# A change to a kernel

A Trainium2 kernel in raw Bass. Each change is traced through the code before it is run; then its result is given, and at the end why.

## The inputs

From the reference program:

~~~python
D_MODEL = 1024
BATCH = 1
SEQ = 256
DEPTH = 1
D_MIX = D_MODEL
ATTN_HEADS = 8
ATTN_HD = 64
ATTN_W = ATTN_HEADS * ATTN_HD
MOBA_BLOCK = 256
MOBA_TOPK = 3
Q_BLOCK = 128
REC_HEADS = 4
REC_DK = 128
REC_DV = 128
REC_W = REC_HEADS * REC_DK
REC_VW = REC_HEADS * REC_DV
REC_CHUNK = 64
PEER_HEADS = 8
PEER_NKEYS = 128
PEER_N = PEER_NKEYS * PEER_NKEYS
PEER_DKEY = 256
PEER_TOPK = 16
PEER_TOKEN_BLOCK = 128
NORM_EPS = 1e-6
IN_WIDTHS = [ATTN_W, ATTN_W, ATTN_W, REC_W, REC_W, REC_VW, REC_VW]
IN_COLS = sum(IN_WIDTHS)
IN_SPLITS = [int(c) for c in np.cumsum(IN_WIDTHS)[:-1]]
DEPTH_2 = 2
CHUNK = 64
HEAD_DIM = 64
CONV_WIDTH = D_MODEL // 2
LRU_WIDTH = D_MODEL // 2
CONV_GROUPS = CONV_WIDTH // HEAD_DIM
LRU_HEADS = LRU_WIDTH // HEAD_DIM
SHORT_CONV_K = 3
LRU_CONV_K = 4
RG_C = 8.0
SB_HEADS = D_MODEL // HEAD_DIM
D_FF = ((8 * D_MODEL // 3 + 255) // 256) * 256
N_MOD = 6
EPS = 1e-6
_drawn_inputs = setup_inputs
def setup_inputs(seed=0):
    out = dict(first_inputs(seed))
    for name, value in second_inputs(seed + 1).items():
        if name != "x":
            out[name + "_2"] = value
    return out
def setup_inputs(seed=0):
    import zlib
    import numpy as np
    out = dict(_drawn_inputs(seed))
    spreads = {}
    factors = {'norm2_g': 4.53,
     'l0_mix_norm_2': 5.714,
     'l0_conv_b_b_2': 64.0,
     'l0_rg_a_b_2': 200.0,
     'l0_rg_x_b_2': 200.0,
     'l0_ffn_norm_2': 43.364,
     'l1_mix_norm_2': 200.0,
     'l1_q_norm_2': 200.0,
     'l1_k_norm_2': 200.0,
     'l1_ffn_norm_2': 53.483}
    for name, (base, spread) in spreads.items():
        noise = np.random.default_rng([zlib.crc32(name.encode()), seed]).standard_normal(out[name].shape)
        drawn = base * np.exp(spread * noise) if base else spread * noise
        out[name] = __import__('jax').numpy.asarray(drawn.astype(out[name].dtype))
    for name, factor in factors.items():
        out[name] = (out[name] * factor).astype(out[name].dtype)
    return out
~~~

## The kernel

This version passes the check below. Parts that the changes do not touch are left out, as marked.

~~~python
from contextlib import ExitStack
import numpy as np
import concourse.bass as bass
from concourse import mybir
F32 = mybir.dt.float32
F32R = mybir.dt.float32r
I32 = mybir.dt.int32
U32 = mybir.dt.uint32
ALU = mybir.AluOpType
ACT = mybir.ActivationFunctionType
AX = mybir.AxisListType
P = 128
D = 1024
T = 256
KT = D // P
# ... lines 16 to 20 left out
FF = 2816
FU = FF // P
LH, LW = 4, 512
# ... lines 24 to 43 stand in the diff
COL = {}
_at = 0
for _name, _n in COLS:
# ... lines 47 to 52 left out
def build(nc, xT, cols_d, w_d, alibi_d, masks_d, ident_d, tri_d, blk_d, sbmask_d, iota_d, subk_d, rg_d,
          u_d, v_d, out):
    with ExitStack() as ctx:
        def sb(name, shape, dt=F32):
            return ctx.enter_context(nc.sbuf_tensor(name, shape, dt))
        def sem(name):
            return ctx.enter_context(nc.semaphore(name))
        psum = ctx.enter_context(nc.psum_tensor("psum", [P, 8 * 512], F32))
        bank = [psum[:, 512 * i:512 * i + 512] for i in range(8)]
# ... lines 62 to 68 stand in the diff
        lnv = sb("lnv", [P, T])
        cols = sb("cols", [P, NCOLS])
        ones = sb("ones", [P, P])
        ident = sb("ident", [P, P])
        mcol = sb("mcol", [P, 96])
        gain = sb("gain", [P, 4, 8])
# ... lines 75 to 81 stand in the diff
        def place(base, items, on=arena):
            at, arena = base, on
            for name, shape, *dt in items:
                n = int(np.prod(shape))
                v = arena[:, at:at + n]
                if dt:
                    v = v.bitcast(dt[0])
                if len(shape) == 2:
                    v = v.rearrange("p (a b) -> p a b", b=shape[1])
                elif len(shape) == 3:
                    v = v.rearrange("p (a b c) -> p a b c", b=shape[1], c=shape[2])
                S[name] = v
                at += n
            assert at <= on.shape[1], (at, items[0][0])
            return at
        place(0, [("qf", (4, 256)), ("fT", (4, 256)), ("lf", (4, 256)), ("kk", (4, 256)), ("cum", (4, 256)),
                  ("D0", (4, 256)), ("D1", (4, 256)), ("K0", (4, 256)), ("K1", (4, 256)),
                  ("Q0", (4, 256)), ("Q1", (4, 256)), ("irow", (2, 512)), ("grow", (2, 512)),
                  ("qa", (4, 256)), ("ka", (4, 256)), ("va", (2, 512)), ("STd", (4, 2, 128)), ("ST01", (4, 128)),
# ... lines 101 to 115 stand in the diff
        second = sb("second", [P, 12544])
        for n, shape in [(f"{n}{i}", [P, 256]) for i in (0, 1) for n in ("fh", "fl")] + \
                        [("yh", [P, KT, T]), ("yl", [P, KT, T]), ("xl", [P, KT, T])] + \
                        [(f"{n}{i}", [P, 2048]) for i in (0, 1) for n in ("whi", "wlo")] + \
                        [(f"{n}{i}", [P, 1024]) for i in (0, 1) for n in ("dhi", "dlo")]:
            tensor = sb(n, shape)
            S[n] = tensor[:, :, :] if len(shape) == 3 else tensor[:, :]
        xl = S["xl"]
        place(0, [("rxp", (4, 259)), ("gg", (4, 256)), ("ac", (4, 256)), ("prod", (4, 258)), ("xr", (4, 256)),
# ... lines 125 to 134 left out
        def r32(ap):
            return ap.bitcast(F32R)
        def col(name, i=0, n=1):
            return cols[:, COL[name][0] + i:COL[name][0] + i + n]
        x_in = sem("x_in")
        const_in = sem("const_in")
        peer_in = sem("peer_in")
        late_in = sem("late_in")
        landed = [sem(f"landed{i}") for i in range(RING)]
        unit_done = sem("unit_done")
        unit_out = [sem(f"unit_out{i}") for i in range(2)]
        ffn_used = sem("ffn_used")
        ffn_silu = sem("ffn_silu")
        bank_full = sem("bank_full")
        norm_sq, norm_sum, norm_rs, norm_out = (sem(n) for n in (
            "norm_sq", "norm_sum", "norm_rs", "norm_out"))
        h_new = sem("h_new")
        dve_seq, act_seq, pool_seq = sem("dve_seq"), sem("act_seq"), sem("pool_seq")
        hg_f, hg_lf, hg_kk, hg_cum, hg_d, hg_e, hg_kq, hg_ps, hg_st = (sem(n) for n in (
            "hg_f", "hg_lf", "hg_kk", "hg_cum", "hg_d", "hg_e", "hg_kq", "hg_ps", "hg_st"))
        rec_o, rec_ss, rec_var, rec_rs, rec_row, rec_t, rec_cat = (sem(n) for n in (
            "rec_o", "rec_ss", "rec_var", "rec_rs", "rec_row", "rec_t", "rec_cat"))
        at_s, at_l, at_mx, at_p, at_pn, at_t, at_pt, at_o, at_cat = (sem(n) for n in (
            "at_s", "at_l", "at_mx", "at_p", "at_pn", "at_t", "at_pt", "at_o", "at_cat"))
        hn_t, sc_ps, sc_in, idx_ready, sc_sub, gate_e, act_gelu, wts_ready, acc_ready, po_t = (
            sem(n) for n in ("hn_t", "sc_ps", "sc_in", "idx_ready", "sc_sub", "gate_e",
# ... lines 161 to 168 stand in the diff
        cat0_full, cat0_hi, z_lo = sem("cat0_full"), sem("cat0_hi"), sem("z_lo")
        w_hi, w_lo, d_hi, d_lo, x_hi, x_lo, f_full, f_hi, f_lo = (sem(n) for n in (
            "w_hi", "w_lo", "d_hi", "d_lo", "x_hi", "x_lo", "f_full", "f_hi", "f_lo"))
        qk_sq, qk_sum, qk_ln, qk_rs, qk_ready, z_ps, z_ln, z_sp, z_ls, z_lk, z_af, z_arg, z_w, z_wm, z_o, z_out = (sem(n) for n in (
            "qk_sq", "qk_sum", "qk_ln", "qk_rs", "qk_ready", "z_ps", "z_ln", "z_sp", "z_ls", "z_lk", "z_af", "z_arg", "z_w", "z_wm",
            "z_o", "z_out"))
        stored = sem("stored")
        class Order:
            def __init__(self, eng, s):
                self.eng, self.s, self.n = eng, s, 0
            def mark(self, ins):
                ins.then_inc(self.s, 1)
                self.n += 1
                return self.n
            def wait(self, n=None):
                self.eng.wait_ge(self.s, self.n if n is None else n)
        H_MIX, H_PEER, H_F, H_L0, H_FFN0, H_L1, H_FINAL = 4, 8, 16, 24, 32, 40, 48
        def wait_unit_out(eng, g, it=0):
            for name, base, per in (("outproj", 0, 1), ("l0out", H_F, 2), ("l1out", H_FFN0, 2)):
                if UNIT0[name] <= g < UNIT0[name] + UNITS[name]:
                    eng.wait_ge(h_new, base + per * (g - UNIT0[name] + 1))
                    return
            for f in (0, 1):
                j = g - UNIT0[f"ffn{f}"]
                if 0 <= j < FU:
                    eng.wait_ge(f_full, it * 4 + (FU * f + j + 1))
                    return
            joined = sum(1 for n in ("outproj", "l0out", "ffn0", "l1out") for j in range(UNITS[n])
                         if UNIT0[n] + j <= g and (UNIT0[n] + j) % 2 == g % 2)
            eng.wait_ge(unit_out[g % 2], it * 2 + (g // 2 + 1 - joined))
        def down_done(f, j):
            return (FU - 1) * f + j + 1
        def looped(eng, lo, hi, body):
            n = (hi - lo) // 4
            with eng.Fori(0, n) as it:
                for u in range(4):
                    body(it * 4 + (lo + u), lo + u, it)
            for j in range(lo + 4 * n, hi):
                body(j, j, 0)
        PO_BANK = [6, 7, 1, 2]
        def flat(ap):
            return ap.rearrange("p a b -> p (a b)")
        block = ctx.enter_context(nc.Block())
# ... lines 212 to 218 stand in the diff
                    return
                if b >= SPLIT0:
                    for f, k in (("ffn0", 0), ("ffn1", 1)):
                        if UNIT0[f] <= b < UNIT0[f] + FU:
                            sp.wait_ge(d_lo, it * 4 + (b - UNIT0[f] + 1 + FU * k))
# ... lines 224 to 241 stand in the diff
                    load(0, g0 + j, w_d[name][j])
                def body(j, u, it):
                    wait_slot(g0 + u, it)
                    load(0, g0 + u, w_d[name][j])
                if n > 4:
                    looped(sp, 4, n, body)
            sp.wait_ge(h_new, H_FINAL)
            sp.dma_start(out, hT[:, :, :]).then_inc(stored, 16)
            sp.wait_ge(stored, 16)
        @block.gpsimd
        def _(pool):
            seq = Order(pool, pool_seq)
            g = nc.gpsimd
            g.memset(ones[:, :], 1.0).then_inc(x_in, 16)
# ... lines 256 to 260 left out
            seq.wait()
            pool.wait_ge(hg_f, 4)
            g.tensor_scalar(flat(S["kk"]), flat(S["fT"]), -1.0, 1.0, ALU.mult, ALU.add).then_inc(hg_kk, 1)
            pool.wait_ge(hg_kk, 1)
            for i, b in enumerate(LEVELS):
# ... lines 266 to 276 left out
                g.tensor_tensor(kd[:, :, 0, :], kk[:, :, 0, :], E[:, :, 0, :], ALU.mult).then_inc(hg_kq, 1)
                g.tensor_tensor(qd[:, :, 1, :], qf[:, :, 1, :], E[:, :, 1, :], ALU.mult).then_inc(hg_kq, 1)
            pool.wait_ge(h_new, H_MIX)
            g.dma_start(S["subk"], subk_d).then_inc(peer_in, 16)
            g.dma_start(S["iota"], iota_d).then_inc(peer_in, 16)
            for ph in range(4):
# ... lines 283 to 287 left out
                for k in range(SLOTS):
                    n = ph * SLOTS + k
                    if n >= GRING and n % 2 == 0:
                        pool.wait_ge(rows_used, n - GRING + 2)
                    g.indirect_dma_start(S["rows"][:, n % GRING, :], None, table,
                                         bass.IndirectOffsetOnAxis(S["idx"][:, tt, k:k + 1], 0)
                                         ).then_inc(row_in[n % GRING], 16)
            pool.wait_ge(h_new, H_F)
# ... lines 296 to 299 left out
            g.tensor_tensor(flat(S["ix"]), flat(S["iT"]), flat(S["xr"]), ALU.mult).then_inc(lru_ix, 1)
# ... lines 301 to 305 left out
            for h in range(SBH):
# ... lines 307 to 309 left out
                g.tensor_tensor(w, w, m, ALU.mult).then_inc(z_wm, 1)
        @block.scalar
        def _(act):
# ... lines 313 to 316 left out
            def norm(n, need_h, xn_free=None, shift=None):
                if n not in (0, 3):
                    load_log_exp()
                if need_h and shift is None:
                    act.wait_ge(h_new, need_h)
                for k in range(KT):
                    if shift is not None:
                        act.wait_ge(h_new, need_h - KT + k + 1)
                    a.activation(sq[:, k, :], hT[:, k, :], ACT.Square).then_inc(norm_sq, 1)
                act.wait_ge(norm_sum, n + 1)
                seq.mark(a.activation(lnv[:, :], NORM[:, 0:T], ACT.Ln, scale=1.0 / D, bias=col("eps")))
                seq.wait()
                a.activation(rstd[:, :], lnv[:, :], ACT.Exp, scale=-0.5).then_inc(norm_rs, 1)
                if shift is not None:
                    for k in range(KT):
                        act.wait_ge(norm_out, 8 * (n - 1) + k + 1)
                        if k == 0:
                            act.wait_ge(unit_done, xn_free)
                        a.activation(r32(xh[:, k, :]), sq[:, k, :], ACT.Identity, bias=shift[:, k:k + 1]
                                     ).then_inc(x_hi, 1)
            def split(g, it=0):
# ... lines 338 to 349 stand in the diff
            load_log_exp()
            act.wait_ge(x_in, 48)
            norm(0, 0)
            a.activation(silc[:, :], col("c", 0, 8), ACT.Silu).then_inc(silc_ready, 1)
# ... lines 354 to 357 left out
            act.wait_ge(lam_a, 1)
            a.activation(small[:, 8:12], small[:, 4:8], ACT.Sigmoid).then_inc(lam_b, 1)
# ... lines 360 to 373 left out
            def at_copy(i):
# ... lines 375 to 377 left out
                a.activation(flat(S[f"PT{i % 2}"]), bank[5][:, :], ACT.Copy).then_inc(at_pt, 1)
# ... lines 379 to 401 left out
            seq.mark(a.activation(S["osm"][:, 40:48], S["osm"][:, 32:40], ACT.Ln, scale=1.0 / P, bias=col("eps")))
            seq.wait()
            a.activation(S["osm"][:, 48:56], S["osm"][:, 40:48], ACT.Exp, scale=-0.5).then_inc(rec_rs, 1)
            for tt in range(TT):
                act.wait_ge(rec_t, tt + 1)
                for h in range(RH):
                    a.activation(S["cat"][:, 4 + h, tt * P:(tt + 1) * P], bank[4 + tt][:, h * P:(h + 1) * P],
                                 ACT.Copy, scale=col("recg", h)).then_inc(rec_cat, 1)
# ... lines 410 to 429 stand in the diff
            act.wait_ge(lam_a, 2)
            seq.mark(a.activation(small[:, 24:28], small[:, 20:24], ACT.Exp, scale=-1.0))
            seq.wait()
            a.activation(small[:, 28:32], small[:, 24:28], ACT.Ln, bias=col("one")).then_inc(lam_b, 1)
            for tt in range(TT):
                act.wait_ge(rows_used, SLOTS * (2 * tt + 1))
                if tt:
                    act.wait_ge(wts_ready, 1)
                a.activation(S["gel"], S["act"][:, tt, :], ACT.Gelu).then_inc(act_gelu, 1)
# ... lines 439 to 445 stand in the diff
                act.wait_ge(unit_done, G0 + j + 1)
                a.activation(S["rxp"][:, 2 * j:2 * j + 2, 3:259],
                             bank[(G0 + j) % 2][:, :].rearrange("p (a t) -> p a t", a=2), ACT.Copy
                             ).then_inc(unit_out[(G0 + j) % 2], 1)
# ... lines 450 to 456 left out
            for b in range(8):
                act.wait_ge(rg_ps, b // 2 + 1)
                dst = S["rT"] if b < 4 else S["iT"]
                a.activation(dst[:, b % 4, :], bank[2 + b // 2][:, 256 * (b % 2):256 * (b % 2) + 256], ACT.Sigmoid,
                             bias=col("ba" if b < 4 else "bx", b % 4)).then_inc(rg_sig, 1)
# ... lines 462 to 473 left out
            a.activation(flat(S["l2"]), flat(S["tT"]), ACT.Ln, bias=col("one")).then_inc(lru_l, 1)
# ... lines 475 to 491 left out
            def silu(f):
                G0 = UNIT0[f"ffn{f}"]
                n0 = FU * f
                def hidden(j, u, it):
                    act.wait_ge(unit_done, it * 4 + (G0 + u + 1))
# ... lines 497 to 502 left out
                    a.activation(r32(S[f"fh{u % 2}"]), S[f"fa{u % 2}"], ACT.Copy).then_inc(f_hi, 1)
# ... lines 504 to 541 left out
            def z_first(h):
# ... lines 543 to 545 left out
                seq.wait()
                seq.mark(a.activation(S[f"ez{b}"], S[f"az{b}"], ACT.Exp, scale=-1.0))
                seq.wait()
                if h >= 2:
                    act.wait_ge(z_sp, h - 1)
                a.activation(S[f"lz{b}"], S[f"ez{b}"], ACT.Ln, bias=col("one")).then_inc(z_ln, 1)
# ... lines 552 to 556 left out
            def z_copy(pr):
                act.wait_ge(z_o, 2 * pr + 2)
                a.activation(r32(S["oTh"][:, pr, :]), bank[6 + pr % 2][:, 0:256], ACT.Copy).then_inc(z_out, 1)
# ... lines 560 to 573 left out
        def _(dve):
            v = nc.vector
            seq = Order(dve, dve_seq)
            def norm(n, gains, dst):
                dve.wait_ge(norm_rs, n + 1)
                for k in range(KT):
                    ins = v.scalar_tensor_tensor(dst[:, k, :], hT[:, k, :], gains[:, k:k + 1], rstd[:, :],
                                                 ALU.mult, ALU.mult)
                    ins.then_inc(h_new if dst is hT else norm_out, 1)
            def norm_split(n, gains, shift):
                dve.wait_ge(norm_sum, n + 1)
                norm(n, gains, sq)
                for k in range(KT):
                    dve.wait_ge(x_hi, 8 * (n - 3) + k + 1)
                    v.scalar_tensor_tensor(r32(xl[:, k, :]), sq[:, k, :], shift[:, k:k + 1], xh[:, k, :],
# ... lines 589 to 601 stand in the diff
            dve.wait_ge(x_in, 48)
            v.tensor_tensor(small[:, 4:8], col("lb", 0, 4), col("lb", 4, 4), ALU.subtract).then_inc(lam_a, 1)
            v.tensor_scalar(small[:, 16:20], col("lam", 0, 4), -1.0, None, ALU.mult).then_inc(dve_seq, 1)
            seq.n += 1
# ... lines 606 to 611 stand in the diff
            wait_unit_out(dve, 2)
            wait_unit_out(dve, 3)
            for h in range(RH):
                v.tensor_scalar(S["fT"][:, h, :], S["fT"][:, h, :], small[:, 12 + h:13 + h], small[:, 8 + h:9 + h],
                                ALU.mult, ALU.add).then_inc(hg_f, 1)
            seq.mark(v.memset(flat(S["D1"]), 1.0))
            seq.wait()
# ... lines 619 to 645 left out
            def at_logits(i):
# ... lines 647 to 650 left out
                v.tensor_tensor(S[f"L{b}"], bank[4][:, :], S["alibi"][:, i, :], ALU.add).then_inc(at_l, 1)
# ... lines 652 to 657 left out
                seq.wait()
                v.tensor_scalar(m, m, -1.0, None, ALU.mult).then_inc(at_mx, 1)
            def at_norm(i):
# ... lines 661 to 666 left out
                seq.wait()
                for h in range(nh):
                    p = S[f"P{b}"][:, h * w:(h + 1) * w]
                    v.tensor_scalar(p, p, s[:, h:h + 1], None, ALU.mult).then_inc(at_pn, 1)
# ... lines 671 to 682 left out
            for u in range(4, 14):
                if u in (6, 7):
                    read_unit(u, flat(S["ka"][:, 2 * (u - 6):2 * (u - 6) + 2, :]))
                if u in (8, 9, 10, 11):
                    c = u % 2
                    dst = S["va"] if u < 10 else S["irow"]
                    dve.wait_ge(unit_done, u + 1)
                    v.tensor_copy(dst[:, :, 256 * c:256 * c + 256],
                                  bank[u % 2][:, :].rearrange("p (a n) -> p a n", a=2)).then_inc(unit_out[u % 2], 1)
                if 0 <= u - 12 < 6:
                    at_store(u - 12)
# ... lines 694 to 699 stand in the diff
                    dve.wait_ge(hg_ps, 9)
                    dve.wait_ge(hg_st, 15)
                    for c in range(2):
                        o = S["STd"][:, 2 * c:2 * c + 2, :, :].rearrange("p a b t -> p (a b) t")
# ... lines 704 to 716 stand in the diff
            dve.wait_ge(rec_rs, 1)
            wait_unit_out(dve, 12)
            wait_unit_out(dve, 13)
            for tt in range(TT):
                o = S[f"orow{tt}"]
                r = S["osm"][:, 48 + 4 * tt:52 + 4 * tt].unsqueeze(2).broadcast_to([P, RH, P])
                seq.mark(v.tensor_tensor(o, bank[2 + tt][:, :].rearrange("p (h e) -> p h e", h=RH), r, ALU.mult))
                seq.wait()
# ... lines 725 to 734 stand in the diff
                seq.mark(last)
                seq.wait()
                for i in range(n):
# ... lines 738 to 740 left out
                seq.wait()
# ... lines 742 to 744 left out
                seq.wait()
# ... lines 746 to 749 left out
            for tt in range(TT):
# ... lines 751 to 753 left out
                seq.wait()
# ... lines 755 to 759 left out
                seq.wait()
                seq.mark(top16(S["cand"], S["cand2"], S["sc"], S["pos"], PH))
                seq.wait()
                seq.mark(v.tensor_scalar(S["posa"], flat(S["pos"]), 4, None, ALU.logical_shift_right))
                seq.mark(v.tensor_scalar(S["posb"], flat(S["pos"]), 15, None, ALU.bitwise_and))
                seq.wait()
                seq.mark(v.tensor_copy(S["fa"], S["posa"]))
                seq.mark(v.tensor_copy(S["fb"], S["posb"]))
                seq.wait()
                f4 = S["if16"].rearrange("p (h c) i -> p h c i", c=2)
                oh = S["oh"]
                for c, (f, e) in enumerate(((S["fa"], S["e1"]), (S["fb"], S["e2"]))):
                    seq.mark(v.tensor_tensor(oh, f.unsqueeze(2).broadcast_to([P, SLOTS, 16]),
                                             S["iota"].unsqueeze(1).broadcast_to([P, SLOTS, 16]), ALU.is_equal))
                    seq.wait()
# ... lines 775 to 777 left out
                    seq.wait()
                    seq.mark(v.tensor_reduce(e, oh, AX.X, ALU.add))
                    seq.wait()
                seq.mark(v.scalar_tensor_tensor(S["e1"], S["e1"], float(NK), S["e2"], ALU.mult, ALU.add))
                seq.wait()
                v.tensor_copy(S["idx"][:, tt, :], S["e1"]).then_inc(idx_ready, 1)
# ... lines 784 to 787 left out
            for ph in range(4):
                tt = ph // 2
                for k in range(SLOTS):
                    n = ph * SLOTS + k
                    row = S["rows"][:, n % GRING, :]
                    dve.wait_ge(row_in[n % GRING], 16 * (n // GRING + 1))
# ... lines 794 to 798 left out
                    if k < 2:
                        v.tensor_scalar(vacc[k], row, w, None, ALU.mult).then_inc(rows_used, 1)
# ... lines 801 to 804 left out
                if ph % 2 == 0:
# ... lines 806 to 808 left out
                    seq.mark(v.tensor_reduce(t8, g3, AX.X, ALU.add))
                    seq.wait()
                    seq.mark(v.reciprocal(t8, t8))
                    seq.wait()
                    seq.mark(v.tensor_tensor(g3, g3, t8.unsqueeze(2).broadcast_to([P, PH, 16]), ALU.mult))
                    seq.wait()
                    dve.wait_ge(act_gelu, tt + 1)
# ... lines 816 to 828 stand in the diff
                    seq.wait()
                    v.tensor_tensor(S["acc"][:, tt, :], vacc[1], S["acc"][:, tt, :], ALU.add).then_inc(acc_ready, 1)
                    dve.wait_ge(acc_ready, tt + 1)
            dve.wait_ge(lam_b, 2)
            seq.mark(v.scalar_tensor_tensor(small[:, 40:44], small[:, 16:20], 0.0, small[:, 28:32], ALU.max, ALU.add))
            seq.wait()
            seq.mark(v.tensor_scalar(small[:, 32:36], small[:, 40:44], 8.0, None, ALU.mult))
            seq.mark(v.tensor_scalar(small[:, 36:40], small[:, 40:44], -8.0, None, ALU.mult))
# ... lines 837 to 847 left out
            dve.wait_ge(h_new, H_F)
            dve.wait_ge(mcol_ready, 4)
# ... lines 850 to 856 left out
            for k in range(4):
                for b in range(LH):
                    src = S["rxp"][:, b, k:k + T]
# ... lines 860 to 868 left out
                if k < 3:
                    seq.wait()
# ... lines 871 to 874 left out
            for j in (6, 7):
                dve.wait_ge(unit_done, G0 + j + 1)
                wait_unit_out(dve, G0 + j - 2)
                c = 2 * (j - 6)
                v.tensor_tensor(S["prod"][:, c:c + 2, 2:258],
                                bank[(G0 + j) % 2][:, :].rearrange("p (a t) -> p a t", a=2),
                                S["ac"][:, c:c + 2, :], ALU.mult).then_inc(unit_out[(G0 + j) % 2], 1)
# ... lines 882 to 886 left out
            for k in range(3):
                for b in range(4):
                    src = S["prod"][:, b, k:k + T]
# ... lines 890 to 895 left out
                seq.wait()
            dve.wait_ge(lru_l, 2)
            v.tensor_tensor(flat(S["l1"]), flat(S["l1"]), flat(S["l2"]), ALU.subtract).then_inc(lru_d, 1)
            for j in (8, 9):
                dve.wait_ge(unit_done, G0 + j + 1)
                c = 2 * (j - 8)
                v.tensor_tensor(flat(S["cv"][:, c:c + 2, :]), bank[(G0 + j) % 2][:, :],
                                flat(S["cv"][:, c:c + 2, :]), ALU.mult).then_inc(unit_out[(G0 + j) % 2], 1)
# ... lines 904 to 907 left out
            seq.wait()
# ... lines 909 to 911 left out
            seq.wait()
# ... lines 913 to 929 left out
            def swiglu(f, m0):
                G0 = UNIT0[f"ffn{f}"]
                def hidden(j, u, it):
# ... lines 933 to 939 left out
                    v.tensor_tensor(r32(fl), fa, fh, ALU.subtract).then_inc(f_lo, 1)
# ... lines 941 to 968 left out
            for i in range(8):
                dst = flat((S["qT"] if i < 4 else S["kT"])[:, 2 * (i % 4):2 * (i % 4) + 2, :])
                dve.wait_ge(qk_rs, i + 1)
                v.scalar_tensor_tensor(dst, dst, small[:, 44:45] if i < 4 else col("kn"), S["rsh"][:, i, :],
                                       ALU.mult, ALU.mult).then_inc(qk_ready, 1)
# ... lines 974 to 976 left out
            def z_first(h):
# ... lines 978 to 980 left out
                v.scalar_tensor_tensor(S[f"sp{b}"], z, 0.0, S[f"lz{b}"], ALU.max, ALU.add).then_inc(z_sp, 1)
# ... lines 982 to 985 left out
                v.tensor_tensor(S[f"lk{b}"], S[f"sp{b}"], S["sbmask"][:, 0, :], ALU.mult).then_inc(z_lk, 1)
                v.scalar_tensor_tensor(S[f"ls{b}"], z, 1.0, S[f"sp{b}"], ALU.mult, ALU.subtract).then_inc(z_ls, 1)
            def z_second(h):
# ... lines 989 to 991 left out
                v.tensor_tensor(S[f"ls{b}"], S[f"ls{b}"], bank[4 + b][:, 0:384], ALU.add).then_inc(z_arg, 1)
# ... lines 993 to 1008 left out
        def _(pe):
            t = nc.tensor
            def norm(n):
                for k in range(KT):
                    pe.wait_ge(norm_sq, 8 * n + k + 1)
                    ins = t.matmul(NORM[:, 0:T], ones[:, :], sq[:, k, :], start=(k == 0), stop=(k == KT - 1))
                ins.then_inc(norm_sum, 1)
            def unit_start(g, it=0, regs=False):
                pe.wait_ge(landed[g % RING], it * 16 + 16 * (g // RING + 1))
# ... lines 1018 to 1024 stand in the diff
                            pe.wait_ge(ready[0], ready[1] + k + 1)
                        ins = t.matmul(bank[g % 2][:, b * T:(b + 1) * T], w[:, b, k, :], src[:, k, :],
# ... lines 1027 to 1033 stand in the diff
                                       src[:, k, tt * P:(tt + 1) * P], w[:, :, k, :],
                                       start=(k == 0), stop=(k == KT - 1))
                ins.then_inc(unit_done, 1)
            THREE = ((0, 0), (0, 1), (1, 0))
            def split_features(g, hi, lo, ready=None):
                pe.wait_ge(w_lo, g - SPLIT0 + 1)
                wait_unit_out(pe, g - 2)
                w = [S[f"{n}{g % 2}"].rearrange("p (b k c) -> p b k c", b=2, k=KT) for n in ("whi", "wlo")]
# ... lines 1042 to 1049 left out
                ins.then_inc(unit_done, 1)
            def split_rows(g, hi, lo):
                pe.wait_ge(w_lo, g - SPLIT0 + 1)
# ... lines 1053 to 1060 left out
                ins.then_inc(unit_done, 1)
            pe.wait_ge(x_in, 48)
            norm(0)
            def level(i):
# ... lines 1065 to 1072 left out
                for h in range(RH):
# ... lines 1074 to 1077 left out
                    for tt in range(TT):
                        at = (2 * (h % 2) + tt) * P
# ... lines 1080 to 1105 left out
            def at_out(i):
# ... lines 1107 to 1114 left out
                for c in range(2 if i < 4 else 4):
                    h = at_head(i, c)
                    for kt in range(2 if i < 4 else 1):
# ... lines 1118 to 1129 stand in the diff
                    pe.wait_ge(const_in, 48)
                if 0 <= u - 10 < 6:
                    at_transpose(u - 10)
                if 0 <= u - 8 < 6:
# ... lines 1134 to 1143 stand in the diff
            for tt in range(TT):
                for h in range(RH):
                    o = bank[2 + tt][:, h * P:(h + 1) * P]
# ... lines 1147 to 1161 left out
            pe.wait_ge(at_cat, 6)
            pe.wait_ge(rec_cat, 8)
            for j in range(4):
# ... lines 1165 to 1177 stand in the diff
                ins.then_inc(hn_t, 1)
            wait_unit_out(pe, UNIT0["peerq"] + 6)
            wait_unit_out(pe, UNIT0["peerq"] + 7)
            pe.wait_ge(peer_in, 32)
            for q in range(8):
                tt = q // 4
                if q >= 2:
                    pe.wait_ge(sc_in, q - 1)
                for c in range(4):
                    hc = 4 * (q % 4) + c
# ... lines 1188 to 1217 stand in the diff
                if q == 0:
                    pe.wait_ge(rows_used, 3 * SLOTS)
                for k in range(4):
                    at = (4 * half + k) * P
                    ins = t.transpose(bank[PO_BANK[q]][:, k * P:(k + 1) * P], S["acc"][:, tt, at:at + P], ident[:, :])
                ins.then_inc(po_t, 1)
            norm(2)
            norm(3)
# ... lines 1226 to 1242 left out
            def swiglu(f):
                G0 = UNIT0[f"ffn{f}"]
                def gate_up(j, u, it):
                    g = G0 + u
                    pe.wait_ge(w_lo, it * 4 + (g - SPLIT0 + 1))
# ... lines 1248 to 1260 left out
                    ins.then_inc(unit_done, 1)
# ... lines 1262 to 1277 left out
                def both(j, u, it):
                    gate_up(j, u, it)
                    down(j - 1, u - 1, it)
# ... lines 1281 to 1354 left out
def layout(I):
# ... lines 1356 to 1358 left out
    w["outproj"] = tiles(I["w_out"][0])
    w["peerq"] = tiles(I["peer_wq"][0])
    ada = [I[f"l{i}_ada_w_2"].reshape(8, 128, 16, 384).transpose(2, 1, 0, 3).reshape(16, 128, 3072) for i in (0, 1)]
    w["ada"] = np.concatenate(ada, axis=0)
    w["l0in"] = tiles(I["l0_w_in_2"])[[8, 9, 6, 7, 2, 3, 4, 5, 0, 1]]
    w["l0out"] = tiles(I["l0_w_out_2"])
    w["ffn0"] = ffn_tiles(*(I[f"l0_ffn_w_{n}_2"] for n in ("gate", "up", "down")))
    w["qkv"] = tiles(I["l1_w_qkv_2"])
    w["l1out"] = tiles(I["l1_w_out_2"])
    w["ffn1"] = ffn_tiles(*(I[f"l1_ffn_w_{n}_2"] for n in ("gate", "up", "down")))
# ... lines 1369 to 1404 left out
    before = (s < t).astype(np.float32)
# ... lines 1406 to 1422 left out
    build(nc, w_d=weights, out=out, **aps)
    r = _run(nc, [arrays], core_ids=[0])
    return np.ascontiguousarray(r.results[0]["out"].transpose(1, 0, 2).reshape(1024, 256).T[None])
~~~

## The check

Each version is built for the chip and then run in the instruction-level simulator with its race detector on. The run must end, and the outputs must be finite and agree with the reference within bounds. A version can fail by a data race, a semaphore race, a deadlock, NaN or inf, wrong values, a read of memory that it has not written, or a refusal by the build. The simulator fills memory that was never written with NaN and refuses most reads of bytes that still belong to an earlier tile.

## Change 1, to the kernel above

~~~diff
--- before.py
+++ after.py
@@ -24,20 +24,26 @@
 SBH = 16
 EPS = 1e-6
 NEG = -1e30
-LAYERS = [("inproj", 14), ("outproj", 4), ("peerq", 8), ("ada", 32), ("l0in", 10), ("l0out", 4),
+LAYERS = [("inproj", 14), ("outproj", 4), ("peerq", 8), ("l0in", 10), ("l0out", 4),
           ("ffn0", FU), ("qkv", 12), ("l1out", 4), ("ffn1", FU)]
 UNIT0, UNITS = {}, {}
 _at = 0
 for _name, _n in LAYERS:
     UNIT0[_name], UNITS[_name] = _at, _n
     _at += _n
-UNIT_COLS = {"ada": 3072, "ffn0": 3072, "ffn1": 3072}
 RING = 4
 RING_COLS = 3072
 ADA_COLS = 384
+ADA_UNITS = 32
+ADA_HALF = 4 * ADA_COLS
+ADA_RING = 5
+ADA_AT = {3: 6, **{g: 3 for g in range(4, 13)}, 13: 6, **{g: 2 for g in range(14, 19)}, **{g: 3 for g in range(19, 24)}}
+ADA_DONE = {g: sum(n for at, n in ADA_AT.items() if at <= g) for g in range(-1, 27)}
+ADA_EARLY = {4: 6, 5: 8, 6: 10, 7: 11}
+assert ADA_DONE[26] == 2 * ADA_UNITS
 GRING = 12
 SPLIT0 = UNIT0["l0in"]
-MCOL_AT = 4 * 512
+MCOL_AT = 7 * 512 + 256
 COLS = [("norm1", 8), ("norm2", 8), ("normf", 8), ("lb", 8), ("recg", 4), ("c", 8), ("adab", 96),
         ("mix0", 8), ("ffng0", 8), ("mix1", 8), ("ffng1", 8), ("wa", 12), ("wb", 16), ("bb", 4),
         ("ba", 4), ("bx", 4), ("lam", 4), ("qn", 1), ("kn", 1), ("one", 1), ("eps", 1)]
@@ -62,7 +68,10 @@
         xrow = [psum[:, 1024:2048], psum[:, 3072:4096]]
         vacc = [psum[:, 1024:2048], psum[:, 2048:3072]]
         NORM = bank[7]
-        ring = sb("ring", [P, RING, RING_COLS])
+        ring = sb("ring", [P, RING * RING_COLS])
+        def slot(g, lo, hi):
+            base = (g % RING) * (2048 if g < SPLIT0 else RING_COLS)
+            return ring[:, base + lo:base + hi]
         hT = sb("hT", [P, KT, T])
         sq = sb("sq", [P, KT, T])
         rstd = sb("rstd", [P, T])
@@ -75,7 +84,7 @@
         silc = sb("silc", [P, 8])
         small = sb("small", [P, 64])
         S = {}
-        ARENA = 32000
+        ARENA = 33536
         first = ExitStack()
         xn = first.enter_context(nc.sbuf_tensor("xn", [P, KT, T], F32))
         arena = first.enter_context(nc.sbuf_tensor("arena", [P, ARENA], F32))
@@ -101,15 +110,19 @@
                   ("L0", (512,)), ("L1", (512,)), ("P0", (512,)), ("P1", (512,)), ("PT0", (4, 128)), ("PT1", (4, 128)),
                   ("alibi", (6, 512)), ("masks", (7, 128), I32), ("osq", (4, 128)), ("orow0", (4, 128)),
                   ("orow1", (4, 128)), ("osm", (64,)), ("cat", (8, 256))])
-        place(0, [("qpT", (16, 256))])
-        place(0, [("acc", (2, 1024)), ("rows", (GRING, 1024)),
-                  ("idx", (2, 128), I32), ("gates", (2, 128)), ("act", (2, 128)), ("gel", (128,)),
+        place(0, [("acc", (2, 1024))])
+        place(0, [("qpT", (16, 256)), ("idx", (2, 128), I32), ("gates", (2, 128)), ("act", (2, 128)), ("gel", (128,)),
                   ("wts", (2, 128)), ("tiny", (64,)),
-                  ("mrow", (2, 384)), ("s0", (16, 128)), ("s1", (16, 128)), ("s2", (16, 128)),
+                  ("s0", (16, 128)), ("s1", (16, 128)), ("s2", (16, 128)),
                   ("v16", (16, 16)), ("i16", (16, 16), U32), ("if16", (16, 16)), ("cand", (8, 256)),
                   ("cand2", (8, 256)), ("sc", (8, 16)), ("pos", (8, 16), U32), ("posa", (128,), U32),
                   ("posb", (128,), U32), ("fa", (128,)), ("fb", (128,)), ("e1", (128,)),
-                  ("e2", (128,)), ("subk", (16, 128)), ("iota", (16,))])
+                  ("e2", (128,)), ("subk", (16, 128)), ("iota", (16,)),
+                  ("rows", (GRING, 1024))])
+        ADA_TOP = ARENA - 3 * ADA_HALF
+        ada_slot = [ring[:, RING * 2048 + ADA_HALF * i:RING * 2048 + ADA_HALF * (i + 1)] for i in range(2)] + \
+                   [arena[:, ADA_TOP + ADA_HALF * i:ADA_TOP + ADA_HALF * (i + 1)] for i in range(3)]
+        ada_acc = [ring[:, 11264 + ADA_COLS * i:11264 + ADA_COLS * (i + 1)] for i in range(2)]
         S["oh"] = S["s2"].rearrange("p a b -> p (a b)").rearrange("p (a b) -> p a b", b=16)
         first.close()
         xh = sb("xh", [P, KT, T])
@@ -161,8 +174,9 @@
                              "act_gelu", "wts_ready", "acc_ready", "po_t"))
         row_in = [sem(f"row_in{i}") for i in range(GRING)]
         rows_used = sem("rows_used")
-        silc_ready, mrow_ready, mcol_ps, mcol_ready, lam_a, lam_b = (sem(n) for n in (
-            "silc_ready", "mrow_ready", "mcol_ps", "mcol_ready", "lam_a", "lam_b"))
+        silc_ready, ada_mac, mcol_ps, mcol_ready, lam_a, lam_b = (sem(n) for n in (
+            "silc_ready", "ada_mac", "mcol_ps", "mcol_ready", "lam_a", "lam_b"))
+        ada_in = [sem(f"ada_in{i}") for i in range(ADA_RING)]
         xr_ready, rg_ps, rg_sig, lru_t, lru_c, lru_l, lru_d, lru_s, lru_ix, cat0_ready, ac_ready = (sem(n) for n in (
             "xr_ready", "rg_ps", "rg_sig", "lru_t", "lru_c", "lru_l", "lru_d", "lru_s", "lru_ix", "cat0_ready",
             "ac_ready"))
@@ -212,7 +226,17 @@
         @block.sync
         def _(sp):
             def load(u, g, src, it=0):
-                sp.dma_start(ring[:, g % RING, 0:src.shape[-1]], src).then_inc(landed[g % RING], 16)
+                sp.dma_start(slot(g, 0, src.shape[-1]), src).then_inc(landed[g % RING], 16)
+            ada_next = [0]
+            def load_ada(upto):
+                while ada_next[0] < min(upto, 2 * ADA_UNITS):
+                    i = ada_next[0]
+                    if i >= ADA_RING:
+                        sp.wait_ge(ada_mac, 4 * (i - ADA_RING + 1))
+                    sp.dma_start(ada_slot[i % ADA_RING],
+                                 w_d["ada"][i // 2][:, ADA_HALF * (i % 2):ADA_HALF * (i % 2) + ADA_HALF]
+                                 ).then_inc(ada_in[i % ADA_RING], 16)
+                    ada_next[0] += 1
             def wait_slot(g, it=0):
                 b = g - RING
                 if b < 0:
@@ -224,18 +248,26 @@
                             return
                     sp.wait_ge(w_lo, it * 4 + (b - SPLIT0 + 1))
                     return
+                if g >= SPLIT0:
+                    return
                 sp.wait_ge(unit_done, it * 4 + (b + 1))
             sp.dma_start(cols[:, :], cols_d).then_inc(x_in, 16)
             sp.dma_start(hT[:, :, :], xT).then_inc(x_in, 16)
-            for j in range(UNITS["inproj"]):
-                wait_slot(j)
-                load(0, j, w_d["inproj"][j])
-            for name in ("outproj", "peerq"):
+            for name in ("inproj", "outproj", "peerq"):
                 g0 = UNIT0[name]
                 for j in range(UNITS[name]):
-                    wait_slot(g0 + j)
-                    load(0, g0 + j, w_d[name][j])
-            for name in ("ada", "l0in", "l0out", "ffn0", "qkv", "l1out", "ffn1"):
+                    g = g0 + j
+                    wait_slot(g)
+                    load(0, g, w_d[name][j])
+                    if g == 3:
+                        load_ada(ADA_RING)
+                    if g >= 4:
+                        load_ada(ADA_EARLY[g] if g in ADA_EARLY else ADA_DONE[g - 5] + ADA_RING)
+            load_ada(2 * ADA_UNITS)
+            sp.wait_ge(unit_done, SPLIT0)
+            sp.wait_ge(ada_mac, 8 * ADA_UNITS)
+            sp.wait_ge(mcol_ps, ADA_UNITS)
+            for name in ("l0in", "l0out", "ffn0", "qkv", "l1out", "ffn1"):
                 g0, n = UNIT0[name], UNITS[name]
                 for j in range(4):
                     wait_slot(g0 + j)
@@ -338,12 +370,12 @@
                 act.wait_ge(landed[g % RING], it * 16 + 16 * (g // RING + 1))
                 if g >= SPLIT0 + 2:
                     act.wait_ge(unit_done, it * 4 + (g - 1))
-                a.activation(r32(S[f"whi{g % 2}"]), ring[:, g % RING, 0:2048], ACT.Copy).then_inc(w_hi, 1)
+                a.activation(r32(S[f"whi{g % 2}"]), slot(g, 0, 2048), ACT.Copy).then_inc(w_hi, 1)
             def split_down(f, j, it=0):
                 g = UNIT0[f"ffn{f}"] + j
                 if j >= 2:
                     act.wait_ge(ffn_used, it * 4 + down_done(f, j - 2))
-                a.activation(r32(S[f"dhi{j % 2}"]), ring[:, g % RING, 2048:3072], ACT.Copy).then_inc(d_hi, 1)
+                a.activation(r32(S[f"dhi{j % 2}"]), slot(g, 2048, 3072), ACT.Copy).then_inc(d_hi, 1)
             def read_unit(g, fn, dst, **kw):
                 act.wait_ge(unit_done, g + 1)
                 a.activation(dst, bank[g % 2][:, :], fn, **kw).then_inc(unit_out[g % 2], 1)
@@ -410,20 +442,10 @@
             norm(1, H_MIX)
             for j in range(8):
                 read_unit(UNIT0["peerq"] + j, ACT.Copy, flat(S["qpT"][:, 2 * j:2 * j + 2, :]))
-            G0 = UNIT0["ada"]
-            def ada_row(j, u, it):
-                act.wait_ge(unit_done, it * 4 + (G0 + u + 1))
-                if not isinstance(j, int) or j >= 2:
-                    act.wait_ge(mcol_ps, it * 4 + (u - 1))
-                a.activation(S["mrow"][0:1, u % 2, :], bank[(G0 + u) % 2][0:1, 0:ADA_COLS], ACT.Copy
-                             ).then_inc(unit_out[(G0 + u) % 2], 1)
             for q in range(8):
                 act.wait_ge(sc_ps, q + 1)
                 a.activation(flat(S[f"s{q // 4}"][:, 4 * (q % 4):4 * (q % 4) + 4, :]), bank[4 + q % 2],
                              ACT.Copy).then_inc(sc_in, 1)
-            for j in range(4):
-                ada_row(j, j, 0)
-            looped(act, 4, 32, ada_row)
             for tt in range(TT):
                 act.wait_ge(sc_sub, tt + 1)
                 a.activation(S["gates"][:, tt, :], S["gates"][:, tt, :], ACT.Exp).then_inc(gate_e, 1)
@@ -439,7 +461,7 @@
             norm(2, H_PEER)
             split(SPLIT0)
             split(SPLIT0 + 1)
-            norm(3, H_F, UNIT0["ada"], shift=mcol[:, 0:8])
+            norm(3, H_F, UNIT0["l0in"], shift=mcol[:, 0:8])
             G0 = UNIT0["l0in"]
             act.wait_ge(h_new, H_F)
             for j in range(2):
@@ -589,13 +611,32 @@
                                            ALU.add, ALU.subtract).then_inc(x_lo, 1)
             def split(g, it=0):
                 dve.wait_ge(w_hi, it * 4 + (g - SPLIT0 + 1))
-                v.tensor_tensor(r32(S[f"wlo{g % 2}"]), ring[:, g % RING, 0:2048], S[f"whi{g % 2}"],
+                v.tensor_tensor(r32(S[f"wlo{g % 2}"]), slot(g, 0, 2048), S[f"whi{g % 2}"],
                                 ALU.subtract).then_inc(w_lo, 1)
             def split_down(f, j, it=0):
                 g, n = UNIT0[f"ffn{f}"] + j, FU * f + j
                 dve.wait_ge(d_hi, it * 4 + (n + 1))
-                v.tensor_tensor(r32(S[f"dlo{j % 2}"]), ring[:, g % RING, 2048:3072], S[f"dhi{j % 2}"],
+                v.tensor_tensor(r32(S[f"dlo{j % 2}"]), slot(g, 2048, 3072), S[f"dhi{j % 2}"],
                                 ALU.subtract).then_inc(d_lo, 1)
+            ada_next = [0]
+            def ada_halves(n):
+                for i in range(ada_next[0], ada_next[0] + n):
+                    m, w, acc = i // 2, ada_slot[i % ADA_RING], ada_acc[i // 2 % 2]
+                    dve.wait_ge(ada_in[i % ADA_RING], 16 * (i // ADA_RING + 1))
+                    if i == 0:
+                        dve.wait_ge(silc_ready, 1)
+                    if i % 2 == 0 and m >= 2:
+                        dve.wait_ge(mcol_ps, m - 1)
+                    for j in range(4):
+                        k = 4 * (i % 2) + j
+                        wk = w[:, ADA_COLS * j:ADA_COLS * (j + 1)]
+                        if k == 0:
+                            v.tensor_scalar(acc, wk, silc[:, k:k + 1], None, ALU.mult).then_inc(ada_mac, 1)
+                        else:
+                            dve.wait_ge(ada_mac, 8 * m + k)
+                            v.scalar_tensor_tensor(acc, wk, silc[:, k:k + 1], acc, ALU.mult, ALU.add
+                                                   ).then_inc(ada_mac, 1)
+                ada_next[0] += n
             def read_unit(g, dst):
                 dve.wait_ge(unit_done, g + 1)
                 v.tensor_copy(dst, bank[g % 2][:, :]).then_inc(unit_out[g % 2], 1)
@@ -606,6 +647,7 @@
             seq.wait()
             v.tensor_tensor(small[:, 20:24], small[:, 16:20], col("lam", 0, 4), ALU.max).then_inc(lam_a, 1)
             norm(0, col("norm1", 0, 8), xn)
+            ada_halves(ADA_AT[3])
             dve.wait_ge(lam_b, 1)
             seq.mark(v.tensor_scalar(small[:, 12:16], small[:, 8:12], -1.0, 1.0, ALU.mult, ALU.add))
             seq.wait()
@@ -694,6 +736,7 @@
                 i = u - 4
                 if i < 7:
                     level_diff(i + 1)
+                ada_halves(1)
                 if i < 8:
                     level_keep(i)
                 if i == 8:
@@ -704,13 +747,18 @@
                         m = ident[:, :].bitcast(I32).unsqueeze(1).broadcast_to([P, 4, P])
                         v.copy_predicated(o, m, bank[2 + c][:, :].rearrange("p (a t) -> p a t", a=4)
                                           ).then_inc(hg_st, 1)
+                ada_halves(1)
                 if 0 <= u - 8 < 6:
                     at_logits(u - 8)
                 if 0 <= u - 9 < 6:
                     at_norm(u - 9)
+                ada_halves(1)
+            ada_halves(2)
             at_norm(5)
             for i in (2, 3, 4, 5):
                 at_store(i)
+                if i == 3:
+                    ada_halves(1)
             for tt in range(TT):
                 dve.wait_ge(rec_ss, tt + 1)
                 v.tensor_reduce(S["osm"][:, 32 + 4 * tt:36 + 4 * tt], S["osq"], AX.X, ALU.add).then_inc(rec_var, 1)
@@ -725,10 +773,19 @@
                 v.tensor_tensor(flat(o), flat(o), S["grow"][:, tt, :], ALU.mult).then_inc(rec_row, 1)
             for j in range(4):
                 g = UNIT0["outproj"] + j
+                ada_halves(ADA_AT[g])
                 dve.wait_ge(unit_done, g + 1)
                 h2 = flat(hT[:, 2 * j:2 * j + 2, :])
                 v.tensor_tensor(h2, bank[g % 2][:, :], h2, ALU.add).then_inc(h_new, 1)
             norm(1, col("norm2", 0, 8), xn)
+            for g in range(UNIT0["peerq"], UNIT0["peerq"] + 6):
+                ada_halves(ADA_AT[g])
+            dve.wait_ge(mcol_ps, ADA_UNITS)
+            seq.mark(v.tensor_tensor(mcol[:, :], psum[:, MCOL_AT:MCOL_AT + 96], col("adab", 0, 96), ALU.add))
+            seq.wait()
+            for i, (n, c) in enumerate((("mix0", 8), ("ffng0", 32), ("mix1", 56), ("ffng1", 80))):
+                v.scalar_tensor_tensor(gain[:, i, :], mcol[:, c:c + 8], 1.0, col(n, 0, 8), ALU.add, ALU.mult
+                                       ).then_inc(mcol_ready, 1)
             def top16(vals, work, top, pos, n):
                 for i in range(n):
                     last = v.max(top[:, i, 0:8], vals[:, i, :])
@@ -816,13 +873,6 @@
                     v.tensor_tensor(S["wts"][:, tt, :], S["gel"], S["gates"][:, tt, :], ALU.mult
                                     ).then_inc(wts_ready, 1)
                     dve.wait_ge(wts_ready, tt + 1)
-                    if ph == 0:
-                        dve.wait_ge(mcol_ps, 32)
-                        seq.mark(v.tensor_tensor(mcol[:, :], psum[:, MCOL_AT:MCOL_AT + 96], col("adab", 0, 96), ALU.add))
-                        seq.wait()
-                        for i, (n, c) in enumerate((("mix0", 8), ("ffng0", 32), ("mix1", 56), ("ffng1", 80))):
-                            v.scalar_tensor_tensor(gain[:, i, :], mcol[:, c:c + 8], 1.0, col(n, 0, 8), ALU.add, ALU.mult
-                                                   ).then_inc(mcol_ready, 1)
                 else:
                     dve.wait_ge(rows_used, SLOTS * (ph + 1))
                     seq.mark(v.tensor_copy(S["acc"][:, tt, :], vacc[0]))
@@ -1018,7 +1068,7 @@
                 if g >= 2:
                     wait_unit_out(pe, g - 2, it)
             def features(g, src, ready=None):
-                w = ring[:, g % RING, 0:2048].rearrange("p (b k c) -> p b k c", b=2, k=KT)
+                w = slot(g, 0, 2048).rearrange("p (b k c) -> p b k c", b=2, k=KT)
                 for b in range(2):
                     for k in range(KT):
                         if ready is not None and b == 0:
@@ -1027,7 +1077,7 @@
                                        start=(k == 0), stop=(k == KT - 1))
                 ins.then_inc(unit_done, 1)
             def rows(g, src):
-                w = ring[:, g % RING, 0:2048].rearrange("p (b k c) -> p b k c", b=2, k=KT)
+                w = slot(g, 0, 2048).rearrange("p (b k c) -> p b k c", b=2, k=KT)
                 for tt in range(TT):
                     for k in range(KT):
                         ins = t.matmul(bank[g % 2][:, tt * 256:tt * 256 + 256].rearrange("p (b c) -> p b c", b=2),
@@ -1118,12 +1168,23 @@
                         ins = t.matmul(bank[6][p0:p0 + 64, c * P:(c + 1) * P], S["va"][:, kt, h * HD:(h + 1) * HD],
                                        pt[:, 2 * c + kt if i < 4 else c, :], start=(kt == 0), stop=(i >= 4 or kt == 1))
                 ins.then_inc(at_o, 1)
+            ada_next = [0]
+            def ada_columns(g, units=None):
+                for m in range(ada_next[0], ADA_DONE[g] // 2 if units is None else units):
+                    pe.wait_ge(ada_mac, 8 * m + 8)
+                    for c in range(3):
+                        at = MCOL_AT + 3 * m + c
+                        ins = t.matmul(psum[:, at:at + 1], ada_acc[m % 2][:, c * P:(c + 1) * P], ones[:, 0:1],
+                                       start=True, stop=True)
+                    ins.then_inc(mcol_ps, 1)
+                    ada_next[0] = m + 1
             for u in range(14):
                 unit_start(u)
                 if u < 8:
                     features(u, xn, (norm_out, 0) if u == 0 else None)
                 else:
                     rows(u, xn)
+                ada_columns(u - 1)
                 if u >= 4 and u - 4 < 9:
                     level(u - 4)
                 if u == 10:
@@ -1134,10 +1195,12 @@
                     at_scores(u - 8)
                 if 0 <= u - 11 < 6:
                     at_out(u - 11)
+            ada_columns(13, 17)
             at_transpose(4)
             at_out(3)
             at_transpose(5)
             at_out(4)
+            ada_columns(13, 18)
             pe.wait_ge(hg_st, 17)
             wait_unit_out(pe, 10)
             wait_unit_out(pe, 11)
@@ -1165,13 +1228,18 @@
                 g = UNIT0["outproj"] + j
                 unit_start(g)
                 features(g, S["cat"])
+                ada_columns(g - 1)
             norm(1)
             for j in range(8):
                 g = UNIT0["peerq"] + j
                 unit_start(g)
                 features(g, xn, (norm_out, 8) if j == 0 else None)
+                ada_columns(g - 1)
+            ada_columns(UNIT0["peerq"] + 7)
             for q in range(4):
                 tt, b = q // 2, [2, 3, 6, 7][q]
+                if q == 3:
+                    pe.wait_ge(mcol_ready, 1)
                 for k in range(4):
                     ins = t.transpose(bank[b][:, k * P:(k + 1) * P],
                                       xn[:, 4 * (q % 2) + k, tt * P:(tt + 1) * P], ident[:, :])
@@ -1188,30 +1256,6 @@
                     ins = t.matmul(bank[4 + q % 2][:, c * P:(c + 1) * P],
                                    S["qpT"][:, hc, tt * P:(tt + 1) * P], S["subk"][:, hc, :], start=True, stop=True)
                 ins.then_inc(sc_ps, 1)
-            pe.wait_ge(silc_ready, 1)
-            G0 = UNIT0["ada"]
-            def ada_unit(j, u, it):
-                g = G0 + u
-                pe.wait_ge(landed[g % RING], it * 16 + 16 * (g // RING + 1))
-                wait_unit_out(pe, g - 2, it)
-                w = ring[:, g % RING, :].rearrange("p (k c) -> p k c", k=KT)
-                for k in range(KT):
-                    ins = t.matmul(bank[g % 2][0:1, 0:ADA_COLS], silc[:, k:k + 1], w[:, k, :],
-                                   start=(k == 0), stop=(k == KT - 1))
-                ins.then_inc(unit_done, 1)
-            def ada_column(j, u, it):
-                wait_unit_out(pe, G0 + u, it)
-                for c in range(3):
-                    at = j * 3 + (c + MCOL_AT)
-                    o = psum[:, at:at + 1] if isinstance(at, int) else psum[:, bass.ds(at, 1)]
-                    ins = t.matmul(o, S["mrow"][0:1, u % 2, c * P:(c + 1) * P], ones[0:1, 0:1], start=True, stop=True)
-                ins.then_inc(mcol_ps, 1)
-            ada_unit(0, 0, 0)
-            def both(j, u, it):
-                ada_unit(j, u, it)
-                ada_column(j - 1, u - 1, it)
-            looped(pe, 1, 32, both)
-            ada_column(31, 31, 0)
             for q in range(4):
                 tt, half = q // 2, q % 2
                 pe.wait_ge(acc_ready, tt + 1)
~~~

### Trace

1. The diff, hunk by hunk.
- Constants: `ada` leaves LAYERS, so inproj is units 0-13, outproj 14-17, peerq 18-25 and l0in starts at 26. ADA_* tables are new. MCOL_AT moves to bank 7, column 256.
- `ring` becomes flat, addressed by `slot(g, lo, hi)`.
- ARENA grows from 32000 to 33536.
- The peer-phase layout is reordered, `mrow` goes, and `ada_slot` and `ada_acc` appear.
- Semaphores: `mrow_ready` goes; `ada_mac` and five `ada_in` arrive.
- SP: `load_ada`, a new load order, and joins before l0in.
- ACT: ring reads through `slot`; `ada_row` removed; `xn_free` renamed.
- DVE: `ada_halves`, its call sites, and the mcol/gain block moved before `top16`.
- PE: `slot` views, `ada_columns`, a `mcol_ready` wait at q == 3, and the old ada matmuls removed.

2. Ring space. Before SPLIT0 the weights take 4*2048 = 8192 columns. `ada_slot[0..1]` takes 8192-11264 and `ada_acc` takes 11264-12032, inside 12288. After SPLIT0 the slots are 3072 wide and overlay all of it, but SP first waits `unit_done` 26, `ada_mac` 256 and `mcol_ps` 32. Those waits cover every reader.

3. Arena. The first layout adds up as 11264 (eleven 1024s), 13312 after grow, 16384 after va, 17920 after ST01, 20992 after PT1, 24960 after masks, 26560 after osm and 28608 after cat. ADA_TOP is 33536-4608 = 28928, so nothing meets. In the peer layout `rows` spans 19408-31696 and overlaps the ada slots. DVE waits `mcol_ps` 32 before `top16`, hence before `idx_ready`, so those slots are dead by the time there are indices. The lines where Pool waits are left out.

4. SBUF total in bytes: ring 49152, hT and sq 16384, rstd and lnv 2048, cols 220*4 = 880, ones and ident 1024, mcol 384, gain 128, silc 32, small 256, xn 8192, arena 134144. The sum is 212624 against about 212,800, so it fits by about 200 bytes, if NCOLS is the sum of the shown list. The second-phase tensors need 12544+19456 = 32000, within the arena's extent.

5. Does bank 7 collide? NORM uses columns 0-255 and mcol uses 256-351. The Trainium skill's PSUM page guards by bank and quadrant, so the columns do not separate them. ACT's Ln of norm 0 precedes `norm_rs`, DVE's norm and the first `ada_mac`, which PE awaits. For norm 1, PE's unit 18 waits `norm_out` before `ada_columns(17)`. The q == 3 transpose waits `mcol_ready`, after DVE's read. The start flag clears only bits, and no accumulation is open across it. Bank 7 use inside left-out level code cannot be judged.

6. Operands. `ada_halves` reads SBUF fp32 with a [P,1] scalar, and `wait_ge(ada_mac, 8*m+k)` orders each accumulate behind the last. The column matmul has K = 128, M = 128, N = 1 and is legal. `silc` is covered by the `silc_ready` wait at i == 0.

7. Counts. ADA_DONE: 3→6, 4→9, ..., 12→33, 13→39, 18→49, 23→64. DVE calls: 6 first, 3 in each of the ten trips u = 4..13 (36 in all), then `ada_halves(2)` (38), then one when i == 3 (39), 8 in outproj, 17 in peerq: 64. The totals agree.

8. The `mcol_ps` loop between DVE and PE. In the initial six, half 4 (m=2) needs `mcol_ps` 1. PE gives it at u=4 from `ada_columns(3)`, which needs only `ada_mac` 8. At DVE trip u=4, half 8 needs 3, and PE has issued 3. At trip 8, half 20 needs 9, and PE u=8 reaches 18//2 = 9. At trip 13, half 34 needs 16, and 33//2 = 16. Half 36 needs 17, from `ada_columns(13, 17)`, whose unit 16 is halves 32-33. Half 38 needs 18, from `ada_columns(13, 18)`, whose unit 17 is halves 34-35. This side does not stick.

9. The load side. After unit 4 SP loads to total 6, then 8, 10 and 11. Unit 8 keeps 11. Unit 9 gives ADA_DONE[4]+5 = 14. Trip u=4 needs 9 and trip u=5 needs 12, which is served. Middle trip u=8 needs 21; at g = 12 SP reaches ADA_DONE[7]+5 = 23 after waiting `unit_done` 9, which PE has once unit 8 is done. It closes.

10. The last inproj stretch. Units 14, 15, 16 and 17 wait `unit_done` 11, 12, 13 and 14, all inproj completions. At g = 17 the limit is ADA_DONE[12]+5 = 33+5 = 38, so `while ada_next[0] < 38` issues halves 0-37. Half 38 is issued only at g = 18 (limit 39+5 = 44), and before it SP runs `wait_slot(18)`: b = 14, so `sp.wait_ge(unit_done, 15)`.

11. Who produces `unit_done` 15? It is unit 14, the first outproj unit. PE reaches it after `pe.wait_ge(at_cat, 6)` and `pe.wait_ge(rec_cat, 8)`. The `rec_cat` increments are ACT copies behind `rec_t`, from PE's work on the normalized rows. DVE produces those rows (`rec_row`) only in its block after the `at_store` loop.

12. Where does DVE need half 38? In `for i in (2, 3, 4, 5): at_store(i); if i == 3: ada_halves(1)`. There `ada_next` is 38, so it waits `ada_in[3] >= 16*(38//5+1)` = 128. Slot 3 has received halves 3, 8, 13, 18, 23, 28 and 33: seven loads, 112. The eighth load is half 38 itself. DVE stands before `at_store(4)`, `rec_var` and `rec_row`.

13. Could the cycle be escaped? SP's queue holds the ada DMA behind the `unit_done` 15 wait. No other engine loads ada. PE cannot skip outproj's waits, and `unit_done` is incremented only by completed units, 14 of them so far. SP waits for PE, PE for ACT and DVE, and DVE for SP. The cycle is independent of timing.

14. Remaining places. The outproj and peerq ada calls, the moved gain block and the SP joins come after this point. With 64 halves and 32 columns they would be consistent.

15. Weighing. Space is tight but fits, bank 7 is ordered on the printed lines, and the recurrence between `ada_mac` and `mcol_ps` holds. One fault is certain on every schedule: half 38 is consumed before the outproj unit that releases its load. The forecast is a hang, with DVE at `ada_in[3]` 128 and SP at `unit_done` 15.

Verdict before the run: it deadlocks (chance of passing: 4 in 100).

### Result

The version deadlocked.

~~~text
DeadlockException: Deadlock detected!
simulate(): machine quiescent with 33 timeline(s) still parked — deadlock:
  core 0 I-158: parked on SemWait { wait: SyncWait { sync_type: semaphore, id: 108, ant_name: Some("unit_done"), wait_mode: sem_ge_imm, wait_value: Some(15), wait_reg: None }, receive_overhead_ns: 0 }
  core 0 I-2424: parked on SemWait { wait: SyncWait { sync_type: semaphore, id: 133, ant_name: Some("rec_var"), wait_mode: sem_ge_imm, wait_value: Some(1), wait_reg: None }, receive_overhead_ns: 8 }
  core 0 I-3859: parked on SemWait { wait: SyncWait { sync_type: semaphore, id: 179, ant_name: Some("ada_in3"), wait_mode: sem_ge_imm, wait_value: Some(128), wait_reg: None }, receive_overhead_ns: 11 }
[cut]
~~~

## Trying a fix

Steps 10 to 13 found it: SP is parked at `unit_done` 15 before unit 18, DVE at `ada_in3` 128 for half 38, and `rec_var` 1 follows from DVE. The cut message names three of 33 timelines. The g = 17 limit must be 39, through `ADA_EARLY`.

~~~diff
--- before.py
+++ after.py
@@ -40,5 +40,5 @@
 ADA_AT = {3: 6, **{g: 3 for g in range(4, 13)}, 13: 6, **{g: 2 for g in range(14, 19)}, **{g: 3 for g in range(19, 24)}}
 ADA_DONE = {g: sum(n for at, n in ADA_AT.items() if at <= g) for g in range(-1, 27)}
-ADA_EARLY = {4: 6, 5: 8, 6: 10, 7: 11}
+ADA_EARLY = {4: 6, 5: 8, 6: 10, 7: 11, 17: 39}
 assert ADA_DONE[26] == 2 * ADA_UNITS
 GRING = 12
~~~

At g = 17 half 38 now needs only `ada_mac` 136, reached in DVE's trip u = 13, after halves 35 to 37 are issued. The g = 18 limit stays 44. Recounted, every outproj and peerq half is released by a unit that does not need it, and `mcol_ps` keeps pace. No space changes. The remaining risk is a race or a bank 7 use that the hang hid in left-out code. Chance of passing: 82 in 100.

The patched version passed the check.

The pass confirms the order through the end of the kernel in the simulator; the patched version was not run on a chip. The patch cures the fault and keeps the whole change. It gives up a little of SP's freedom: `load_ada(39)` at g = 17 may hold SP for `ada_mac` 136. "must be 39" is too strict: a limit of 40 closes it too, since half 39 needs half 34, consumed in trip u = 13. The count `ada_mac` 136 may also be reached before halves 35 to 37 are issued, because half 33 was loaded at g = 16; it is the issue of half 38 that follows theirs in SP's order.

## Why change 1 failed

The rule comes from the code: each engine stops at its wait, and here the only increment that would release it lies behind the cycle. Before the change `ada` was a layer of its own after peerq, consumed by PE, so DVE asked for no half between `at_store` calls and no attention work stood behind such a load. The waits would park a chip as well (not run).

The trace in hindsight. The trace's verdict was right, and steps 10 to 13 decided it. Step 11's link from `rec_cat` through `rec_t` to `rec_row` rests partly on left-out lines, as do steps 3 and 5 for Pool's waits and for bank 7 inside the level code. Two slips decide nothing. In step 1 the parameter `xn_free` keeps its name, and only the argument passed for it changes, with the value 26 either way. The 32 in step 14 counts ada units of three columns each, so there are 96 columns.

The patched version keeps the layout, bank and `mcol_ps` arrangement that steps 2 to 8 examined, and its pass settles those doubts for the simulator only.

To carry over. When a prefetch schedule is indexed by another engine's unit count, compare, at every consumer call, the highest item consumed with the highest item issued before the first wait of the producer that cannot be met until that call has returned. A wait that can be met without the call does no harm: DVE takes halves 39 and 40 before it waits for unit 14, and their load waits for `unit_done` 15, but PE completes unit 14 without them. Do so above all where a call falls after the last unit of one phase and before the first of the next.
